# A change to a kernel

A Trainium2 kernel in raw Bass. Each change is traced through the code before it is run; then its result is given, and at the end why.

## The inputs

From the reference program:

~~~python
D_MODEL = 1024
BATCH = 1
SEQ = 1024
DEPTH = 1
N_ATTN_HEADS = 8
HEAD_DIM = 64
ATTN_WIDTH = N_ATTN_HEADS * HEAD_DIM
CONV_GROUPS = 8
CONV_WIDTH = 512
CONV_K = 3
D_FF = 4 * D_MODEL
PLE_DIM = 256
Q_BLOCK = 128
EPS = 1e-6
SPLIT_SIZES = (ATTN_WIDTH, ATTN_WIDTH, ATTN_WIDTH, CONV_WIDTH, CONV_WIDTH, CONV_WIDTH, D_MODEL, D_MODEL)
SPLIT_POINTS = tuple(int(v) for v in np.cumsum(SPLIT_SIZES)[:-1])
D_IN = sum(SPLIT_SIZES)
DEPTH_2 = 2
N_MEM = 256
BLOCK_Q = 128
MIX_WIDTH = D_MODEL
MEM_WIDTH = D_MODEL // 4
MAIN_WIDTH = MIX_WIDTH - MEM_WIDTH
MEM_HEADS = 4
MEM_DIM = MEM_WIDTH // MEM_HEADS
MLA_V = 64
MLA_HEADS = MAIN_WIDTH // MLA_V
MLA_NOPE = 64
MLA_ROPE = 32
MLA_QK = MLA_NOPE + MLA_ROPE
Q_LORA = 384
KV_LORA = 256
ROPE_THETA = 10000.0
MAX_POS_OFFSET = 4096
FOX_DIM = 64
FOX_HEADS = MAIN_WIDTH // FOX_DIM
N_A = (DEPTH_2 + 1) // 2
N_B = DEPTH_2 // 2
A_IN = Q_LORA + KV_LORA + MLA_ROPE + MEM_WIDTH + MIX_WIDTH
_drawn_inputs = setup_inputs
def setup_inputs(seed=0):
    out = dict(first_inputs(seed))
    for name, value in second_inputs(seed + 1).items():
        if name != "x":
            out[name + "_2"] = value
    return out
def setup_inputs(seed=0):
    import zlib
    import numpy as np
    out = dict(_drawn_inputs(seed))
    spreads = {}
    factors = {'g_ple': 8.0,
     'norm_pre_2': 5.145,
     'norm_post_2': 7.744,
     'mem_norm_2': 8.0,
     'q_norm_a_2': 8.0,
     'kv_norm_a_2': 8.0}
    for name, (base, spread) in spreads.items():
        noise = np.random.default_rng([zlib.crc32(name.encode()), seed]).standard_normal(out[name].shape)
        drawn = base * np.exp(spread * noise) if base else spread * noise
        out[name] = __import__('jax').numpy.asarray(drawn.astype(out[name].dtype))
    for name, factor in factors.items():
        out[name] = (out[name] * factor).astype(out[name].dtype)
    return out
~~~

## The kernel

This version passes the check below. Parts that the changes do not touch are left out, as marked.

~~~python
from contextlib import ExitStack
import numpy as np
import concourse.bass as bass
from concourse import mybir
F32 = mybir.dt.float32
F32R = mybir.dt.float32r
I32 = mybir.dt.int32
ALU = mybir.AluOpType
ACT = mybir.ActivationFunctionType
AX = mybir.AxisListType
P = 128
S = 1024
D = 1024
KT = D // P
HALF = 512
N_MEM = 256
# ... lines 17 to 23 left out
MAIN_TILES = 6
# ... lines 25 to 52 left out
    def now(self, what):
        return self.counts.get(what if isinstance(what, str) else id(what), 0)
    def take(self, what, k=1):
        before = self.now(what)
        self.counts[what if isinstance(what, str) else id(what)] = before + k
        return before
    def next(self, what, k=1):
        return self.take(what, k) + k
def program(nc, wall, vecs, consts, xt, pt, memt, pos, spill_x, spill_o, spill_out, spill_gate, out):
# ... lines 62 to 70 left out
    id_r = sb("id_r", [P, P], F32R)
    neg_r = sb("neg_r", [P, 2, 256], F32R)
# ... lines 73 to 76 left out
    wh = sb("wh", [P, 2, KT, P], F32R)
    wl = sb("wl", [P, 2, KT, P], F32R)
# ... lines 79 to 87 left out
    hh = sb("hh", [P, KT, S], F32R)
    hl = sb("hl", [P, KT, S], F32R)
    small = sb("small", [P, 64], F32)
    rt, rs = (small[:, 0:8], small[:, 32:40]), small[:, 8:16]
    nm, rsum, rinv = (small[:, a:a + 4] for a in (20, 24, 28))
    region = nc.sbuf_base
    def at(unit, name, shape, dt, extra=0):
        with ExitStack() as s:
            if unit or extra:
                s.enter_context(nc.sbuf_tensor(name + "_below", [P, unit * UNIT // 4 + extra // 4], F32))
# ... lines 98 to 101 left out
    ident, ones = con[:, C_ID:C_ID + P], con[:, C_ONE:C_ONE + P]
# ... lines 103 to 107 left out
    pads = [(at(8 + 4 * i, f"qp_h{i}", [P, 2, S], F32R), at(10 + 4 * i, f"qp_l{i}", [P, 2, S], F32R)) for i in range(2)]
# ... lines 109 to 142 left out
    km_h = [at(18 + 2 * i, f"km_h{i}", [P, 2, N_MEM], F32R) for i in range(2)]
    km_l = [at(18 + 2 * i, f"km_l{i}", [P, 2, N_MEM], F32R, 2048) for i in range(2)]
    vm_h = [at(19 + 2 * i, f"vm_h{i}", [P, 2, 2 * P], F32R) for i in range(2)]
    vm_l = [at(19 + 2 * i, f"vm_l{i}", [P, 2, 2 * P], F32R, 2048) for i in range(2)]
    prob = [[at(16, "prob00", [P, S], F32), at(17, "prob01", [P, S], F32)],
            [at(22, "prob10", [P, S], F32), at(23, "prob11", [P, S], F32)]]
    pt_h = [at(24 + i, f"pt_h{i}", [P, HALF], F32R) for i in range(2)]
    pt_l = [at(24 + i, f"pt_l{i}", [P, HALF], F32R, 2048) for i in range(2)]
    ot, mem_ot = at(26, "ot", [P, S], F32), at(0, "mem_ot", [P, S], F32)
    a_row, cq_acc = at(26, "a_row", [P, S], F32), at(23, "cq_acc", [P, S], F32)
    cq_t, ckv_t = at(3, "cq_t", [P, 3, S], F32), at(6, "ckv_t", [P, 2, S], F32)
# ... lines 154 to 179 left out
    gt, gt_late = ([at(u + i, f"gt{u + i}", [P, S], F32) for i in range(2)] for u in (1, 16))
    go = [at(22 + i, f"go{i}", [P, S], F32) for i in range(4)]
    mem_o = [at(13 + i, f"mem_o{i}", [P, S], F32) for i in range(2)]
    ps = ctx.enter_context(nc.psum_tensor("ps", [P, 2, S], F32))
    aux = ctx.enter_context(nc.psum_tensor("aux", [P, 2, HALF], F32))
    row = aux[:, :, :].rearrange("p a b -> p (a b)")
    ob = ctx.enter_context(nc.psum_tensor("ob", [P, 2, HALF], F32))
# ... lines 187 to 189 left out
    ot_out, spill_done, end_out = map(sem, ("ot_out", "spill_done", "end_out"))
    w_high, w_split, slab_begun, work_done = map(sem, ("w_high", "w_split", "slab_begun", "work_done"))
    work_free = [sem(f"work_free{i}") for i in range(2)]
# ... lines 193 to 205 left out
    nm_ready, pn_ready, pt_done = map(sem, ("nm_ready", "pn_ready", "pt_done"))
    pth_ready, ptl_ready, oa_done, oa_taken = map(sem, ("pth_ready", "ptl_ready", "oa_done", "oa_taken"))
# ... lines 208 to 217 left out
    ms_done, ms_free = map(sem, ("ms_done", "ms_free"))
# ... lines 219 to 228 left out
    SB_UNITS = []
    for pair in range(SB_PAIRS):
        for chunk in range(2):
            for kb in range(4 * chunk + 3, -1, -1):
                first = min(max(kb * P - chunk * HALF, 0), HALF - 256)
# ... lines 234 to 238 left out
    def sb_piece(step):
        pair, u = divmod(step, NU // SB_PAIRS)
# ... lines 241 to 243 left out
            if 0 < pair < SB_PAIRS:
                return piece, a, b, pair, 4 * (pair - 1) + ("q", "k", "v", "vt").index(piece)
# ... lines 246 to 265 stand in the diff
    B_DVE_FIRST = {1: "ones", 5: "out q", 7: "ones v", 9: "out k", 10: "bias row low", 11: "key row", 12: "low q", 13: "out v",
                   16: "other key row"}
    B_DVE_LAST = {5: "log", 6: "scan", 7: "high", 8: "low", 9: "bias row", 10: "key base", 11: "bias", 13: "low k"}
    HEAD_TILES = [(c, kb, max(kb * P - c * HALF, 0)) for c in range(2) for kb in range(4 * c + 4)]
    N_HT = len(HEAD_TILES)
    AV_LAG, MLA_LEAD, FOX_LEAD = 2, 5, 5
# ... lines 272 to 292 left out
        pair, c = divmod(step + FOX_AHEAD, 2 * N_HT)
# ... lines 294 to 297 left out
        pair, j = divmod(step, 2 * N_HT)
# ... lines 299 to 303 left out
    def widths(keys):
        return [(0, min(keys, HALF))] + ([(HALF, keys)] if keys > HALF else [])
    LO, HI = slice(0, 64), slice(64, P)
    @block.sync
    def _(sp):
# ... lines 309 to 352 left out
    def _(pe):
        t = Tally()
        def work():
            w = t.take("work")
            if w >= 2:
                pe.wait_ge(work_free[w % 2], w // 2)
            return w, w % 2
        def evacuated(w):
            pe.wait_ge(work_free[w % 2], w // 2 + 1)
        def slab():
            s = t.take("slab")
            pe.wait_ge(w_split, s + 1)
            t.fresh = True
            return s % 2
# ... lines 367 to 381 left out
        def product(ks, rh, rl, n=S, ready=None, sl=None, read=None):
            sl = slab() if sl is None else sl
            w, slot = work()
            proj(slot, sl, ks, rh, rl, n, ready, read)
            return w
# ... lines 387 to 417 left out
        def transposes(src, n, slab_next=False):
# ... lines 419 to 432 left out
        def square_sums(k, ktiles, n, bank=0):
# ... lines 434 to 437 left out
        def tile_sums(ktiles, n, bank=0, slab_next=False):
# ... lines 439 to 449 left out
        def sums_so_far(ktiles, late, bank=0):
# ... lines 451 to 455 left out
        def late_sum(k, bank=0):
# ... lines 457 to 562 left out
        two_products(hh, hl, ready, begun=False)
        for piece in ("v", "vt"):
# ... lines 565 to 570 left out
        for step in range(NU + 3):
# ... lines 572 to 604 left out
        norm_row(S, slab_next=True)
# ... lines 606 to 629 left out
        pe.matmul(ob[:, 1, 0:8], zero_r[:, :].bitcast(F32), ones[:, 0:8], start=True, stop=True,
                  skip_group_check=True).then_inc(slab_begun, 1)
        two_products(hh, hl, with_late_sums(norm_tiles(KT)), between=lambda: norm_row(S), lead=3)
        for m in range(2, KT):
            product(range(KT), hh, hl, ready=(lambda i: norm_row(N_MEM) if i == 5 else None) if m == 4 else None,
                    read=gate_tile if m == KT - 1 else None)
            if m == 2:
                pe.wait_ge(macc_ready, 1)
                clear_sums(1)
                column_sums(m_acc, N_MEM, 1).then_inc(mstat_done, 1)
        mready, ready = norm_tiles(KT), norm_tiles(KT)
        product(range(KT), hh, hl, ready=with_late_sums(ready))
        product(range(KT), hh, hl, ready=lambda i: norm_row(S) if i == 1 else None)
        def memory_product(ready=None):
            return product(range(KT), m_h, m_l, n=N_MEM, ready=ready)
        def memory_turned(ws):
            for j in range(2):
                evacuated(ws[j])
# ... lines 648 to 650 left out
        ws = [memory_product() for _ in range(2)]
        memory_product()
# ... lines 653 to 772 stand in the diff
        def output(two):
            ready = from_split(KT)
            if two:
                two_products(y_h, y_l, ready, order=A_ORDER)
            for m in range(2 if two else 0, KT):
# ... lines 778 to 786 stand in the diff
        tile_sums(2, S, 1, slab_next=True)
        state = {}
        assert w6 % 2 == LATENT
        neg_q = neg_r[:, 0, 0:P]
        def latent_product(sl, ks, first, last, rh, rl, at_k):
            for k in ks:
                for j, (lw, r) in enumerate(((wh, rh), (wh, rl), (wl, rh))):
                    for a in (0, HALF):
                        m = pe.matmul(ps[:, LATENT, a:a + HALF], lw[:, sl, k, :], r[:, k - at_k, a:a + HALF],
                                      start=(k == first and j == 0), stop=(k == last and j == 2))
                        if t.fresh:
                            m.then_inc(slab_begun, 1)
# ... lines 799 to 825 left out
        def softmax(heads, mx, max_operands, max_ready, parts, parts_ready, value_operands, value_ready, dgs):
            T, M, G = t.take("tiles", heads * N_HT), t.take("maxima", 8 * heads), t.take("sums", 2 * heads)
            def maximum(h, i):
                n, keys = 8 * h + i, (i + 1) * P
                if n > 0:
                    pe.wait_ge(mx_free, M + n)
                if i == 0:
                    max_ready(h)
                q, k = max_operands(h)
                for a, b in widths(keys):
                    pe.matmul(ps[:, mx, a:b], q[:, i * P:(i + 1) * P], k[:, a:b], start=True, stop=(b < keys),
                              skip_group_check=True)
                pe.matmul(ps[:, mx, keys - P:keys], id_r[:, :], neg_q, start=False, stop=True,
                          skip_group_check=True).then_inc(mx_done, 1)
            def scores(u):
                h, i = divmod(u, N_HT)
                c, kb, n0 = HEAD_TILES[i]
                if u >= 2:
                    pe.wait_ge(ph_ready, T + u - 1)
                if i == 0:
                    parts_ready(h)
                if kb == 0:
                    pe.wait_ge(dg_ready, M + 8 * h + 4 * c + 4)
                st = aux[:, u % 2, n0:HALF]
                for j, (k, q) in enumerate(parts(h)):
                    pe.matmul(st, k[:, kb * P:(kb + 1) * P], q[:, c * HALF + n0:(c + 1) * HALF],
                              start=(j == 0), stop=False, skip_group_check=True)
                m = pe.matmul(st, ones_r[:, :], dgs[:, c, n0:HALF], start=False, stop=(kb < 4 * c), skip_group_check=True)
                if kb >= 4 * c:
                    m = pe.matmul(aux[:, u % 2, n0:n0 + P], neg_q, id_r[:, :], start=False, stop=True,
                                  skip_group_check=True)
                m.then_inc(st_done, 1)
            def values(u):
                h, i = divmod(u, N_HT)
                c, kb, n0 = HEAD_TILES[i]
                g, last = 2 * h + c, kb == 4 * c + 3
                if i == 0:
                    value_ready(h)
                if kb == 0 and g >= 2:
                    pe.wait_ge(ot_made, G + g - 1)
                pe.wait_ge(ph_ready, T + u + 1)
                ph, pl = px_h[u % 4][:, n0:HALF], px_l[u % 4][:, n0:HALF]
                v_ones, v_low = value_operands(h, kb)
                pe.matmul(ob[:, g % 2, n0:HALF], v_ones, ph, start=(kb == 0), stop=False, skip_group_check=True)
                pe.matmul(ob[0:64, g % 2, n0:HALF], v_low, ph, start=False, stop=False, skip_group_check=True)
                pe.wait_ge(pl_ready, T + u + 1)
                pe.matmul(ob[:, g % 2, n0:HALF], v_ones, pl, start=False, stop=last,
                          skip_group_check=True).then_inc(at_done, 1)
# ... lines 874 to 880 left out
        maximum, scores, values = softmax(
            MLA_HEADS, MLA_MAX, lambda h: (qa[h % 2][0], ka[h % 2][0]), latent_max_ready,
            lambda h: [(ka[h % 2][a], qa[h % 2][b]) for a, b in ((0, 0), (0, 1), (1, 0))], latent_parts_ready,
            lambda h, kb: (v1[h % 2][:, kb, :], vl[h % 2][:, kb, :]), lambda h: pe.wait_ge(vl_ready, h + 1), dg)
# ... lines 885 to 900 left out
        w7, slot = work()
        t.fresh = False
        last_gate(sl, slot, range(5))
        latent_kv(0)
        t.fresh = True
# ... lines 906 to 908 left out
        for step in range(-MLA_LEAD, 0):
            maximum(*maximum_of(step, MLA_LEAD, MLA_HEADS))
        for step in range(MLA_HEADS * N_HT + AV_LAG):
# ... lines 912 to 947 left out
        two_products(hh, hl, with_late_sums(norm_tiles(KT), 4), between=lambda: norm_row(S))
# ... lines 949 to 952 left out
        heads = 2 * FOX_PAIRS
# ... lines 954 to 960 left out
        maximum, scores, values = softmax(
            heads, FOX_MAX, lambda h: (fqb[h % 2], fkb[h % 2]), fox_max_ready,
            lambda h: [(fkb[h % 2], fqb[h % 2]), (fkx[h % 2], fqx[h % 2])], fox_parts_ready,
            lambda h, kb: (fv1[h % 2][:, kb, :], fvl[:, h % 2, kb, :]), lambda h: pe.wait_ge(fvl_ready, h + 1), fdg)
        for step in range(-FOX_AHEAD, heads * N_HT + AV_LAG):
# ... lines 966 to 984 left out
    def _(act):
        t = Tally()
        def work():
            w = t.take("work")
            act.wait_ge(work_done, w + 1)
            return w, w % 2
        def skip(n=1):
            t.take("work", n)
        def evacuated(w):
            act.wait_ge(work_free[w % 2], w // 2 + 1)
        def chain(ins):
            ins.then_inc(act_chain, 1)
            act.wait_ge(act_chain, t.next(act_chain))
        def copy(out_, in_, scale=1.0):
            return act.activation(out_, in_, ACT.Copy, scale=scale)
        def take_out(dst, func=ACT.Copy, n=S, **kw):
# ... lines 1001 to 1003 left out
        def square(src, n=S):
# ... lines 1005 to 1008 left out
        def roots(n, d, bank=0, late=0):
            act.wait_ge(sq_used, t.now(sq_used) - late)
            act.activation(rt[bank][:, 0:n // P], ob[:, bank, 0:n // P], ACT.Sqrt, bias=ccol(C_EPS), scale=1.0 / d).then_inc(rt_ready, 1)
        def norm_stats(src, ktiles, n, d, ready=None):
# ... lines 1013 to 1021 left out
        def norm_tiles(ktiles, n, dst, between=None, tmp=nt):
# ... lines 1023 to 1049 left out
        for piece in ("q", "k", "v", "vt"):
            w, slot = work()
            sb_take(piece, 0, slot, work_free[slot])
        for step in range(NU + 4):
# ... lines 1054 to 1204 left out
        def q_high(i):
            w = t.take("work")
            evacuated(w)
            copy(pads[i][0][LO, 0, :], q_f[i][LO, 0, :])
            copy(pads[i][0][HI, 1, :], q_f[i][HI, 1, :]).then_inc(high_ready, 1)
# ... lines 1210 to 1219 left out
        def turned_out(layer, j):
            w, slot = work()
            copy(vm_h[layer][:, :, j * P:(j + 1) * P], ps[:, slot, 0:N_MEM].rearrange("p (k f) -> p k f", k=2)).then_inc(high_ready, 1)
# ... lines 1223 to 1239 left out
        slab_high(7)
        keys_out(1, 1)
        values_out(0)
# ... lines 1243 to 1309 stand in the diff
                    exponential(step, 0)
# ... lines 1311 to 1321 stand in the diff
                    act.wait_ge(oa_done, o + 1)
                    if c == 0 and h == 2:
                        act.wait_ge(ot_out, t.now(ot_out))
                    copy(ot[(LO, HI)[h % 2], c * 256:(c + 1) * 256], ob[0:64, o % 2, 0:256]).then_inc(oa_taken, 1)
                    if c == 3 and h % 2 == 1:
# ... lines 1327 to 1332 stand in the diff
            act.dma_start(gate_t[:, 0:KT - 1, :], spill_gate.rearrange("k p s -> p k s")[:, 0:KT - 1, :]).then_inc(gate_in, 16)
        def residual():
            act.wait_ge(spill_done, spilled[0])
            act.dma_start(xold_t[:, :, :], spill_x).then_inc(xold_in, 16)
        def gates_of_b():
            barrier(act, t, act_end)
            act.wait_ge(ot_out, t.now(ot_out))
            base = t.take(tile_ready, KT)
            def fetch(m):
                act.dma_start(go[m % 4][:, :], spill_out[m]).then_inc(out_in[m % 4], 16)
            for m in range(4):
                fetch(m)
            for m in range(KT):
                last = t.take("work")
                evacuated(last)
# ... lines 1348 to 1352 left out
            act.wait_ge(work_done, last + 1)
        def output():
            residual()
            for m in range(KT):
# ... lines 1357 to 1363 stand in the diff
        square(ckv_t[:, 0, :])
        w5 = t.take("work")
        skip()
        act.wait_ge(table_ready, 1)
        act.activation(trig[HI, :], ang[1][HI, :], ACT.Sin).then_inc(sin_ready, 1)
        roots(S, 384, 0, late=1)
        square(ckv_t[:, 1, :])
        act.wait_ge(ot_out, 32)
# ... lines 1372 to 1399 left out
        parts = {2: latent_q_nope, 3: latent_q_high, 4: latent_kv, 5: latent_k_high, 6: latent_v_high}
        def softmax(heads, lead, dgs, sums):
            T, M, G = t.take("tiles", heads * N_HT), t.take("maxima", 8 * heads), t.take("sums", 2 * heads)
            def diagonal(h, i):
# ... lines 1404 to 1407 left out
                act.activation(dgs[:, i // 4, i % 4 * P:(i % 4 + 1) * P], ident, ACT.Identity,
                               scale=nm[:, n % 4:n % 4 + 1]).then_inc(dg_ready, 1)
# ... lines 1410 to 1466 left out
        tile, _ = softmax(MLA_HEADS, MLA_LEAD, dg, inv)
# ... lines 1468 to 1470 left out
        for step in range(-MLA_LEAD, MLA_HEADS * N_HT + AV_LAG + 5):
# ... lines 1472 to 1484 left out
        for q in pads:
            for part in q:
                copy(part[HI, 0, :], con[HI, 0:S], 0.0)
                last = copy(part[LO, 1, :], con[LO, 0:S], 0.0)
# ... lines 1489 to 1504 left out
        def fox_high(what, h):
            pair, rows = h // 2, (LO, HI)[h % 2]
# ... lines 1507 to 1514 left out
            if what == "q":
                copy(fqb[h % 2][rows, :], fqr[rows, :]).then_inc(fq_ready, 1)
            else:
                copy(fkb[h % 2][rows, :], fkr[rows, :]).then_inc(fk_ready, 1)
        fox_start = {}
        def forget(what):
            if what == "shift":
                evacuated(fox_start["f"])
                chain(act.activation(fx[:, :], fx[:, :], ACT.Identity, bias=vcol(V_BF)))
            elif what == "abs":
                chain(act.activation(fe[:, :], fx[:, :], ACT.Abs))
            elif what == "exp":
                chain(act.activation(fe[:, :], fe[:, :], ACT.Exp, scale=-1.0))
            elif what == "ln":
                act.activation(fe[:, :], fe[:, :], ACT.Ln, bias=ccol(C_ONE), scale=1.0).then_inc(ln_ready, 1)
            elif what == "vt":
# ... lines 1531 to 1538 stand in the diff
            if piece == "vt":
                fox_out(piece, pair)
# ... lines 1541 to 1547 left out
    def _(dve):
        t = Tally()
        def work():
            w = t.take("work")
            dve.wait_ge(work_done, w + 1)
            return w, w % 2
        def skip(n=1):
            t.take("work", n)
        def evacuated(w):
            dve.wait_ge(work_free[w % 2], w // 2 + 1)
# ... lines 1558 to 1560 left out
        def chain(ins):
            dve.wait_ge(dve_chain, link(ins))
        def low(dst, src, hi):
            return dve.tensor_tensor(dst, src, hi.bitcast(F32), ALU.subtract)
# ... lines 1565 to 1567 left out
        def norm_row(n, bank=0):
# ... lines 1569 to 1571 left out
        def square_adder(ktiles, late=1, last=None):
            first = t.take("sq", ktiles)
# ... lines 1574 to 1590 left out
        def norm_tiles(src, ktiles, n, gain, hi, lo, between=None, tmp=nt):
# ... lines 1592 to 1603 left out
        def norm(src, ktiles, n, gain, hi, lo, bank=0):
            norm_row(n, bank)
            norm_tiles(src, ktiles, n, gain, hi, lo)
        def update(ysrc, xsrc, dst, gain, ready=upd_ready, low_part=None, squares=None):
# ... lines 1608 to 1635 left out
        for dst, c in ((tri_r, C_TRI), (rest_r, C_REST), (id_r, C_ID)):
# ... lines 1637 to 1659 left out
        for piece in ("q", "k", "v", "vt"):
            w, slot = work()
            sb_take(piece, 0, slot, work_free[slot])
        for step in range(NU + 4):
# ... lines 1664 to 1751 left out
        update(y_t, x_t, x_t, V_POST, low_part=low_part, squares=square_adder(KT, 4))
# ... lines 1753 to 1790 left out
        update(y_t, x_t, x_t, V_POSTMLP, low_part=ple_low, squares=square_adder(KT, 2))
# ... lines 1792 to 1863 left out
        skip(2)
# ... lines 1865 to 1868 left out
        slab_low(7)
        keys_out(1, 1)
# ... lines 1871 to 1909 stand in the diff
            scaled_out(gate_t[:, m, :] if m == KT - 1 else tiles[m % 2][:, :])
# ... lines 1911 to 1952 stand in the diff
            for m in range(KT):
                w, slot = work()
# ... lines 1955 to 1957 left out
                dve.tensor_tensor(g, ps[:, slot, :], f_row[:, :], ALU.mult).then_inc(work_free[slot], 1)
# ... lines 1959 to 1961 left out
                dve.wait_ge(high_ready, t.next(high_ready))
                low(y_l[:, m, :], g, y_h[:, m, :]).then_inc(tile_split, 1)
# ... lines 1964 to 1975 left out
        def rope(slot, dst):
            chain(dve.tensor_tensor(dst[64:96, :], ps[64:96, slot, :], trig[64:96, :], ALU.mult))
# ... lines 1978 to 1984 stand in the diff
        a0, a1, a2 = (a[HI, :] for a in ang)
        chain(dve.tensor_copy(a0, posi[HI, :]))
        chain(dve.tensor_scalar(a1, a0, ccol(C_INV, HI), None, ALU.mult))
        chain(dve.tensor_scalar(a2, a1, 1.0 / (2 * np.pi), None, ALU.mult))
        chain(dve.tensor_scalar(a2, a2, ccol(C_OFF, HI), None, ALU.add))
        chain(dve.tensor_scalar(a2, a2, 12582912.0, None, ALU.add))
        chain(dve.tensor_scalar(a2, a2, -12582912.0, None, ALU.add))
        turn = 2 * np.pi
        c1 = 6.28125
        c2 = float(np.float32(np.round((turn - c1) * 2 ** 21) / 2 ** 21))
# ... lines 1995 to 2000 left out
        w, slot = work()
        chain(dve.tensor_tensor(ps[HI, slot, :], ps[HI, slot, :], a_row[HI, :], ALU.mult))
        dve.wait_ge(sin_ready, t.next(sin_ready))
# ... lines 2004 to 2028 left out
        parts = {2: latent_rope, 4: latent_q_low, 6: latent_k_low, 7: latent_v_low}
        def softmax(heads, lead, mx, sums, ot_free):
            T, M, G = t.take("tiles", heads * N_HT), t.take("maxima", 8 * heads), t.take("sums", 2 * heads)
            def maximum(h, i):
                n = 8 * h + i
                dve.wait_ge(mx_done, M + n + 1)
                if n >= 4:
                    dve.wait_ge(dg_ready, M + n - 3)
                dve.tensor_reduce(nm[:, n % 4:n % 4 + 1], ps[:, mx, 0:(i + 1) * P], AX.X, ALU.max, negate=True).then_inc(mx_free, 1)
# ... lines 2038 to 2085 left out
        for step in range(-MLA_LEAD, MLA_HEADS * N_HT + AV_LAG + 2):
# ... lines 2087 to 2109 left out
        w, slot = work()
# ... lines 2111 to 2151 left out
        def fox_low(what, h):
            pair, rows, other = h // 2, (LO, HI)[h % 2], (HI, LO)[h % 2]
# ... lines 2154 to 2158 left out
            elif what == "q":
                dve.wait_ge(fq_ready, h + 1)
                dve.tensor_copy(fqx[h % 2][rows, :], fqb[h % 2][rows, :].bitcast(F32))
                low(fqx[h % 2][other, :], fqr[rows, :], fqb[h % 2][rows, :]).then_inc(fqx_ready, 1)
            elif what == "k":
                dve.wait_ge(fk_ready, h + 1)
                dve.tensor_copy(fkx[h % 2][other, :], fkb[h % 2][rows, :].bitcast(F32))
                low(fkx[h % 2][rows, :], fkr[rows, :], fkb[h % 2][rows, :]).then_inc(fkx_ready, 1)
# ... lines 2167 to 2170 left out
        def fox_out(piece, pair, by_row=f_row):
            dve.wait_ge(fpiece_done, fox_number(piece, pair) + 1)
            if piece == "q":
                dve.wait_ge(fqx_ready, 2 * pair)
                out_ = dve.scalar_tensor_tensor(out=fqr[:, :], in0=ps[:, FOX_SLOT, :], scalar=SCALE_64, in1=by_row[:, :],
                                                op0=ALU.mult, op1=ALU.mult)
            else:
                if piece == "k":
                    dve.wait_ge(fkx_ready, 2 * pair)
# ... lines 2180 to 2186 stand in the diff
            if step == -5:
                chain(dve.tensor_copy(f_row[:, :], b_row[:, :]))
            elif step == -4:
                fox_low("v", 0)
            elif step == -3:
# ... lines 2192 to 2214 left out
    for pair in range(SB_PAIRS):
# ... lines 2216 to 2233 left out
    for layer in range(2):
# ... lines 2235 to 2250 left out
    for pair in range(FOX_PAIRS):
# ... lines 2252 to 2267 left out
    before = i[:, None] < i[None, :]
# ... lines 2269 to 2276 left out
    for qi in range(2):
# ... lines 2278 to 2290 left out
def kernel(**inputs):
# ... lines 2292 to 2309 left out
    args = [nc.dram_tensor(n, v.shape, mybir.dt.from_np(v.dtype), kind="ExternalInput").ap() for n, v in arrays.items()]
    args.append(nc.dram_tensor("spill_x", [P, KT, S], F32).ap())
    args.append(nc.dram_tensor("spill_o", [SB_PAIRS, P, 2, S], F32).ap())
    args.append(nc.dram_tensor("spill_out", [KT, P, S], F32).ap())
    args.append(nc.dram_tensor("spill_gate", [KT, P, S], F32).ap())
    args.append(nc.dram_tensor("out_t", [D, S], F32, kind="ExternalOutput").ap())
# ... lines 2316 to 2318 left out
~~~

## The check

Each version is built for the chip and then run in the instruction-level simulator with its race detector on. The run must end, and the outputs must be finite and agree with the reference within bounds. A version can fail by a data race, a semaphore race, a deadlock, NaN or inf, wrong values, a read of memory that it has not written, or a refusal by the build. The simulator fills memory that was never written with NaN and refuses most reads of bytes that still belong to an earlier tile.

## Change 1, to the kernel above

~~~diff
--- before.py
+++ after.py
@@ -246,20 +246,13 @@
         return None, 0, 0, 0, 0
     def first_of_chunk(u):
         return SB_UNITS[u][2] == 4 * SB_UNITS[u][1] + 3
-    def attention_steps(heads, pieces):
-        table, group = pieces
-        steps = []
-        for n in range(4 * heads + 1):
-            h, c = divmod(n, 4)
-            following = h // group + 1
-            if group == heads:
-                piece = table.get(n)
-            else:
-                piece = table.get((h % group, c)) if following * group < heads else None
-            steps.append((n if n < 4 * heads else None, n - 1 if n > 0 else None, piece, following))
-        return steps
-    MEMORY = ({i + 2: piece for i, piece in enumerate(["cq0", "cq1", "cq2", "ckv0", "ckv1"] + [f"gate{m}" for m in range(5)])}, 4)
-    MEM_STEPS, MEM_SLOT, FOX_SLOT = 16, 0, 1
+    MEM_STEPS, MEM_SLOT, MEM_TURN, FOX_SLOT = 16, 0, 1, 1
+    A_PIECES = ["cq0", "cq1", "cq2", "ckv0", "ckv1"] + [f"gate{m}" for m in range(5)]
+    A_UNITS = len(A_PIECES) * KT // MEM_STEPS
+    def a_units(step):
+        return [divmod(u, KT) for u in range(A_UNITS * step, A_UNITS * (step + 1))] if step < MEM_STEPS else []
+    def a_pieces(step):
+        return [A_PIECES[p] for p, k in a_units(step) if k == KT - 1]
     B_PARTS = {1 + 4 * i + j: (piece, 2 * j, 2 * j + 2) for i, piece in enumerate(("q", "k", "v")) for j in range(4)}
     B_PARTS[14] = ("vt", 0, 8)
     B_ACT = {1: "shift", 2: "abs", 3: "exp", 4: "ln", 9: "q", 10: "k", 15: "vt", 16: "v"}
@@ -653,120 +646,75 @@
         memory_turned(ws)
         memory_product()
         memory_turned([memory_product() for _ in range(2)])
-        def attend(heads, pieces, project, q_of, k_of, v_of, rows, keys_of, causal, bias=None):
-            def scores(n, qi):
-                h, c = divmod(n, 4)
-                keys = keys_of(c)
-                w, slot = work()
+        def mem_scores(layer, n, dst):
+            h, c = divmod(n, 4)
+            if n > 0:
+                pe.wait_ge(ms_free, 2 * (MEM_STEPS * layer + n))
+            for qi in range(2):
                 q0 = c * 256 + qi * P
-                q, k = q_of(h), k_of(h)
-                parts = [(q[0], k[0], rows), (q[0], k[1], rows), (q[1], k[0], rows)]
-                parts = [(l[0:rows, q0:q0 + P], r, n_rows) for l, r, n_rows in parts]
-                if bias:
-                    if qi == 0:
-                        pe.wait_ge(ahead_ready, t.next(ahead_ready))
-                    parts.append((bias[0][:, q0:q0 + P], bias[1], P))
-                for a, b in widths(keys):
-                    masked = causal and b == keys
-                    for j, (l, r, n_rows) in enumerate(parts):
-                        m = pe.matmul(ps[:, slot, a:b], l, r[0:n_rows, a:b], start=(j == 0),
-                                      stop=(j == len(parts) - 1 and not masked), skip_group_check=True)
-                    if masked:
-                        m = pe.matmul(ps[:, slot, b - 256:b], id_r[:, :], neg_r[:, qi, :], start=False, stop=True,
-                                      skip_group_check=True)
-                m.then_inc(work_done, 1)
-            def turn(n, j):
-                if j == 0:
-                    pe.wait_ge(pn_ready, t.next(pn_ready, 2))
-                g = t.take("pt")
-                if g >= 2:
-                    pe.wait_ge(ptl_ready, g - 1)
-                for kbl in range(2):
-                    for qi in range(2):
-                        kb = 2 * j + kbl
-                        m = pe.transpose(aux[:, g % 2, kbl * 256 + qi * P:kbl * 256 + (qi + 1) * P],
-                                         prob[n % 2][qi][:, kb * P:(kb + 1) * P], ident)
-                m.then_inc(pt_done, 1)
-                return g
-            def values(n, g, j):
-                h, c = divmod(n, 4)
-                o = t.now("oa")
-                if j == 0:
-                    if o >= 2:
-                        pe.wait_ge(oa_taken, o - 1)
-                pe.wait_ge(ptl_ready, g + 1)
-                last = j == keys_of(c) // 256 - 1
-                for kbl in range(2):
-                    kb = 2 * j + kbl
-                    for i, (l, r) in enumerate(((0, pt_h), (1, pt_h), (0, pt_l))):
-                        m = pe.matmul(ob[0:64, o % 2, 0:256], v_of(h, kb)[l], r[g % 2][:, kbl * 256:(kbl + 1) * 256],
-                                      start=(kb == 0 and i == 0), stop=(last and kbl == 1 and i == 2), skip_group_check=True)
-                if last:
-                    t.take("oa")
-                    m.then_inc(oa_done, 1)
-            for now, before, piece, following in attention_steps(heads, pieces):
-                groups = keys_of(before % 4) // 256 if before is not None else 0
-                turned = []
-                if now == 0:
-                    for w in (t.now("work") - 1, t.now("work") - 2):
-                        evacuated(w)
-                for i in range(2):
-                    if now is not None:
-                        scores(now, i)
-                    if i < groups:
-                        turned.append(turn(before, i))
-                if piece:
-                    project(piece, following)
-                for j in range(groups):
-                    values(before, turned[j], j)
-                    if j + 2 < groups:
-                        turned.append(turn(before, j + 2))
-        def memory_attention():
-            attend(4, MEMORY, lambda piece, group: product(range(KT), hh, hl),
-                   lambda h: [q[:, h % 2, :] for q in pads[h // 2]], lambda h: (km_h[0][:, h // 2, :], km_l[0][:, h // 2, :]),
-                   lambda h, kb: (vm_h[0][:, kb, h * 64:h * 64 + 64], vm_l[0][:, kb, h * 64:h * 64 + 64]),
-                   P, lambda c: N_MEM, False)
+                (qh, ql), (kh, kl) = [q[:, h % 2, q0:q0 + P] for q in pads[h // 2]], (km_h[layer], km_l[layer])
+                for j, (l, r) in enumerate(((qh, kh), (qh, kl), (ql, kh))):
+                    m = pe.matmul(dst[:, qi * N_MEM:(qi + 1) * N_MEM], l, r[:, h // 2, :], start=(j == 0), stop=(j == 2),
+                                  skip_group_check=True)
+            m.then_inc(ms_done, 1)
+        def mem_turn(n):
+            pe.wait_ge(pn_ready, t.next(pn_ready, 2))
+            g = t.take("pt")
+            if g >= 1:
+                pe.wait_ge(ptl_ready, g)
+            for kb in range(2):
+                for qi in range(2):
+                    m = pe.transpose(aux[:, MEM_TURN, kb * 256 + qi * P:kb * 256 + (qi + 1) * P],
+                                     prob[n % 2][qi][:, kb * P:(kb + 1) * P], ident)
+            m.then_inc(pt_done, 1)
+            return g
+        def mem_values(layer, n, g):
+            h, o = n // 4, t.take("oa")
+            if o >= 2:
+                pe.wait_ge(oa_taken, o - 1)
+            pe.wait_ge(ptl_ready, g + 1)
+            for kb in range(2):
+                vh, vl_ = [v[layer][:, kb, h * 64:h * 64 + 64] for v in (vm_h, vm_l)]
+                for i, (l, r) in enumerate(((vh, pt_h), (vl_, pt_h), (vh, pt_l))):
+                    m = pe.matmul(ob[0:64, o % 2, 0:256], l, r[g % 2][:, kb * 256:(kb + 1) * 256],
+                                  start=(kb == 0 and i == 0), stop=(kb == 1 and i == 2), skip_group_check=True)
+            m.then_inc(oa_done, 1)
+        def memory_attention_beside_latent():
+            def unit(p, k):
+                if k == 0:
+                    t.a_slab = slab()
+                    t.a_slot = work()[1]
+                for j, (lw, r) in enumerate(((wh, hh), (wh, hl), (wl, hh))):
+                    for a in (0, HALF):
+                        m = pe.matmul(ps[:, t.a_slot, a:a + HALF], lw[:, t.a_slab, k, :], r[:, k, a:a + HALF],
+                                      start=(k == 0 and j == 0), stop=(k == KT - 1 and j == 2))
+                        if t.fresh:
+                            m.then_inc(slab_begun, 1)
+                            t.fresh = False
+                if k == KT - 1:
+                    m.then_inc(work_done, 1)
+            for step in range(MEM_STEPS + 1):
+                units = a_units(step)
+                if step < MEM_STEPS:
+                    mem_scores(0, step, aux[:, 0, :])
+                for u in units[:2]:
+                    unit(*u)
+                if step > 0:
+                    g = mem_turn(step - 1)
+                for u in units[2:]:
+                    unit(*u)
+                if step > 0:
+                    mem_values(0, step - 1, g)
         def memory_attention_beside_fox():
-            def scores(n):
-                h, c = divmod(n, 4)
-                for qi in range(2):
-                    if n > 0:
-                        pe.wait_ge(ms_free, 2 * n - 1 + qi)
-                    q0 = c * 256 + qi * P
-                    (qh, ql), (kh, kl) = [q[:, h % 2, q0:q0 + P] for q in pads[h // 2]], (km_h[1], km_l[1])
-                    for j, (l, r) in enumerate(((qh, kh), (qh, kl), (ql, kh))):
-                        m = pe.matmul(ps[:, MEM_SLOT, qi * HALF:qi * HALF + N_MEM], l, r[:, h // 2, :], start=(j == 0), stop=(j == 2),
-                                      skip_group_check=True)
-                    m.then_inc(ms_done, 1)
-            def turn(n):
-                pe.wait_ge(pn_ready, t.next(pn_ready, 2))
-                g = t.take("pt")
-                pe.wait_ge(ptl_ready, g - 1)
-                for kb in range(2):
-                    for qi in range(2):
-                        m = pe.transpose(aux[:, g % 2, kb * 256 + qi * P:kb * 256 + (qi + 1) * P],
-                                         prob[n % 2][qi][:, kb * P:(kb + 1) * P], ident)
-                m.then_inc(pt_done, 1)
-                return g
-            def values(n, g):
-                h, o = n // 4, t.take("oa")
-                pe.wait_ge(oa_taken, o - 1)
-                pe.wait_ge(ptl_ready, g + 1)
-                for kb in range(2):
-                    vh, vl_ = [v[1][:, kb, h * 64:h * 64 + 64] for v in (vm_h, vm_l)]
-                    for i, (l, r) in enumerate(((vh, pt_h), (vl_, pt_h), (vh, pt_l))):
-                        m = pe.matmul(ob[0:64, o % 2, 0:256], l, r[g % 2][:, kb * 256:(kb + 1) * 256],
-                                      start=(kb == 0 and i == 0), stop=(kb == 1 and i == 2), skip_group_check=True)
-                m.then_inc(oa_done, 1)
             for step in range(MEM_STEPS + 1):
                 if step < MEM_STEPS:
-                    scores(step)
+                    mem_scores(1, step, ps[:, MEM_SLOT, 0:HALF])
                 if step > 0:
-                    g = turn(step - 1)
+                    g = mem_turn(step - 1)
                 if step in B_PARTS:
                     fox_part(*B_PARTS[step], 0)
                 if step > 0:
-                    values(step - 1, g)
+                    mem_values(1, step - 1, g)
         def gates():
             for m in range(KT):
                 product(range(KT), hh, hl)
@@ -778,9 +726,10 @@
                 product(range(KT), y_h, y_l, ready=ready if m == 0 else None)
             tile_sums(KT, S)
             norm_row(S, slab_next=two)
-        memory_attention()
+        memory_attention_beside_latent()
         product(range(KT), hh, hl)
         product(range(KT), hh, hl)
+        pe.wait_ge(oa_taken, t.now("oa"))
         tile_sums(3, S, 0)
         readyq, readykv = norm_tiles(3), norm_tiles(2)
         w6 = product(range(KT), hh, hl, ready=lambda i: norm_row(S) if i == 1 else None)
@@ -1243,67 +1192,18 @@
         values_out(1)
         turned_out(1, 0)
         turned_out(1, 1)
-        def attend(heads, pieces, project, keys_of, tile_of, ot):
-            def turned():
-                g = t.take("pt")
-                act.wait_ge(pt_done, g + 1)
-                copy(pt_h[g % 2][:, :], aux[:, g % 2, :]).then_inc(pth_ready, 1)
-            for now, before, piece, following in attention_steps(heads, pieces):
-                groups = keys_of(before % 4) // 256 if before is not None else 0
-                for i in range(2):
-                    if i < groups:
-                        turned()
-                    if now is not None:
-                        keys = keys_of(now % 4)
-                        w = t.take("work")
-                        j = (2 * now + i) % 4
-                        act.wait_ge(nm_ready, t.next(nm_ready))
-                        act.activation(prob[now % 2][i][:, 0:keys], ps[:, w % 2, 0:keys], ACT.Exp, bias=nm[:, j:j + 1],
-                                       scale=1.0, accum_out=rsum[:, j:j + 1]).then_inc(work_free[w % 2], 1)
-                if piece:
-                    project(piece, following)
-                for _ in range(2, groups):
-                    turned()
-                if before is not None:
-                    h, c = divmod(before, 4)
-                    rows = (LO, HI)[h % 2]
-                    o = t.take("oa")
-                    act.wait_ge(oa_done, o + 1)
-                    if c == 0 and h % 2 == 0:
-                        if t.now(ot_out) > 0:
-                            act.wait_ge(ot_out, t.now(ot_out))
-                    copy(ot[rows, c * 256:(c + 1) * 256], ob[0:64, o % 2, 0:256]).then_inc(oa_taken, 1)
-                    if c == 3 and h % 2 == 1:
-                        act.wait_ge(oa_taken, t.now("oa"))
-                        act.dma_start(spill_out[tile_of(h // 2)], ot[:, :]).then_inc(ot_out, 16)
-                        t.take(ot_out, 16)
         def gate_with_silu(m, w, dst):
             evacuated(w)
             act.activation(dst, dst, ACT.Silu).then_inc(silu_ready, 1)
             if m < KT - 1:
                 act.wait_ge(silu_ready, m + 1)
                 act.dma_start(spill_gate[m], dst).then_inc(gate_out[m % 2], 16)
-        def memory_attention():
-            gate_works = {}
-            def piece_out(piece, group):
-                if piece.startswith("c"):
-                    skip()
-                else:
-                    m = int(piece[4:])
-                    gate_works[m] = t.take("work")
-                    if m > 0:
-                        gate_with_silu(m - 1, gate_works[m - 1], gt[(m - 1) % 2][:, :])
-                        act.preload_act_table_set("natural_log_exp_and_others")
-            attend(4, MEMORY, piece_out, lambda c: N_MEM, lambda pair: MAIN_TILES + pair, mem_ot)
-            gate_with_silu(4, gate_works[4], gt[0][:, :])
-        def memory_attention_beside_fox(extra):
-            q_high(0)
-            q_high(1)
-            extra["f"] = t.take("work")
+        def memory_attention(layer, src, ot, extra):
             def exponential(n, i):
                 j = (2 * n + i) % 4
-                act.wait_ge(nm_ready, t.next(nm_ready))
-                act.activation(prob[n % 2][i][:, 0:N_MEM], ps[:, MEM_SLOT, i * HALF:i * HALF + N_MEM], ACT.Exp, bias=nm[:, j:j + 1],
+                if i == 0:
+                    act.wait_ge(nm_ready, t.next(nm_ready))
+                act.activation(prob[n % 2][i][:, 0:N_MEM], src[:, i * N_MEM:(i + 1) * N_MEM], ACT.Exp, bias=nm[:, j:j + 1],
                                scale=1.0, accum_out=rsum[:, j:j + 1]).then_inc(ms_free, 1)
             for step in range(MEM_STEPS + 1):
                 if step < MEM_STEPS:
@@ -1311,11 +1211,10 @@
                 if step > 0:
                     g = t.take("pt")
                     act.wait_ge(pt_done, g + 1)
-                    copy(pt_h[g % 2][:, :], aux[:, g % 2, :]).then_inc(pth_ready, 1)
+                    copy(pt_h[g % 2][:, :], aux[:, MEM_TURN, :]).then_inc(pth_ready, 1)
                 if step < MEM_STEPS:
                     exponential(step, 1)
-                if step in B_ACT:
-                    extra["do"](B_ACT[step])
+                extra(step)
                 if step > 0:
                     h, c = divmod(step - 1, 4)
                     o = t.take("oa")
@@ -1327,6 +1226,20 @@
                         act.wait_ge(oa_taken, t.now("oa"))
                         act.dma_start(spill_out[MAIN_TILES + h // 2], ot[:, :]).then_inc(ot_out, 16)
                         t.take(ot_out, 16)
+        def memory_attention_beside_latent():
+            gate_works = {}
+            def pieces_out(step):
+                for piece in a_pieces(step):
+                    if piece.startswith("c"):
+                        skip()
+                        continue
+                    m = int(piece[4:])
+                    gate_works[m] = t.take("work")
+                    if m > 0:
+                        gate_with_silu(m - 1, gate_works[m - 1], gt[(m - 1) % 2][:, :])
+                        act.preload_act_table_set("natural_log_exp_and_others")
+            memory_attention(0, aux[:, 0, :], mem_ot, pieces_out)
+            gate_with_silu(4, gate_works[4], gt[0][:, :])
         def gates_from_dram():
             act.wait_ge(gate_out[0], 16 * 4)
             act.wait_ge(gate_out[1], 16 * 3)
@@ -1357,7 +1270,7 @@
                 take_out_with_square(z_t[:, m, :])
             roots(S, D)
         act.wait_ge(spill_done, spilled[0])
-        memory_attention()
+        memory_attention_beside_latent()
         act.dma_start(posi[HI, :], pos.partition_broadcast(64)).then_inc(pos_in, 16)
         for k in range(3):
             square(cq_t[:, k, :])
@@ -1531,8 +1444,11 @@
                 fox_out("vt", 0)
             else:
                 fox_high(what, 0)
-        fox_start["do"] = forget
-        memory_attention_beside_fox(fox_start)
+        q_high(0)
+        q_high(1)
+        fox_start["f"] = t.take("work")
+        memory_attention(1, ps[:, MEM_SLOT, 0:HALF], ot,
+                         lambda step: forget(B_ACT[step]) if step in B_ACT else None)
         for step in range(-FOX_AHEAD, 2 * FOX_PAIRS * N_HT + AV_LAG + 5):
             fox_tile(step)
             piece, pair = fox_step(step, FOX_OUT)
@@ -1871,39 +1787,6 @@
         skip(2)
         turned_out(1, 0)
         turned_out(1, 1)
-        def attend(heads, pieces, project, keys_of):
-            def maximum(n, qi):
-                w, slot = work()
-                i = (2 * n + qi) % 4
-                dve.tensor_reduce(nm[:, i:i + 1], ps[:, slot, 0:keys_of(n % 4)], AX.X, ALU.max, negate=True).then_inc(nm_ready, 1)
-                return w
-            def normed(n, qi, w):
-                i = (2 * n + qi) % 4
-                evacuated(w)
-                chain(dve.reciprocal(rinv[:, i:i + 1], rsum[:, i:i + 1]))
-                p = prob[n % 2][qi][:, 0:keys_of(n % 4)]
-                dve.tensor_scalar(p, p, rinv[:, i:i + 1], None, ALU.mult).then_inc(pn_ready, 1)
-            def turned():
-                g = t.take("pt")
-                dve.wait_ge(pth_ready, t.next(pth_ready))
-                low(pt_l[g % 2][:, :], aux[:, g % 2, :], pt_h[g % 2][:, :]).then_inc(ptl_ready, 1)
-            for now, before, piece, following in attention_steps(heads, pieces):
-                groups = keys_of(before % 4) // 256 if before is not None else 0
-                ws = []
-                for i in range(2):
-                    if now is not None:
-                        ws.append(maximum(now, i))
-                    if i < groups:
-                        turned()
-                for i in range(2):
-                    if now is not None:
-                        normed(now, i, ws[i])
-                    if i + 2 < groups and not piece:
-                        turned()
-                if piece:
-                    project(piece, following)
-                    for _ in range(2, groups):
-                        turned()
         def gate_scaled(m, tiles=gt):
             if 2 <= m < KT - 1:
                 dve.wait_ge(gate_out[m % 2], 16 * (m // 2))
@@ -1911,42 +1794,39 @@
         def scaled_out(dst):
             w, slot = work()
             dve.tensor_tensor(dst, ps[:, slot, :], a_row[:, :], ALU.mult).then_inc(work_free[slot], 1)
-        def memory_attention():
-            def piece_out(piece, group):
-                if piece.startswith("cq"):
-                    scaled_out(cq_t[:, int(piece[2:]), :])
-                elif piece.startswith("ckv"):
-                    scaled_out(ckv_t[:, int(piece[3:]), :])
-                else:
-                    gate_scaled(int(piece[4:]))
-            attend(4, MEMORY, piece_out, lambda c: N_MEM)
-        def memory_attention_beside_fox(extra):
-            def maximum(n, qi):
-                i = 2 * n + qi
-                dve.wait_ge(ms_done, i + 1)
-                dve.tensor_reduce(nm[:, i % 4:i % 4 + 1], ps[:, MEM_SLOT, qi * HALF:qi * HALF + N_MEM], AX.X, ALU.max,
+        def memory_attention(layer, src, first, last):
+            def maxima(n):
+                dve.wait_ge(ms_done, MEM_STEPS * layer + n + 1)
+                dve.tensor_reduce(nm[:, 2 * n % 4:2 * n % 4 + 2], src.rearrange("p (q k) -> p q k", q=2), AX.X, ALU.max,
                                   negate=True).then_inc(nm_ready, 1)
             def normed(n, qi):
                 i = 2 * n + qi
-                dve.wait_ge(ms_free, i + 1)
+                dve.wait_ge(ms_free, 2 * MEM_STEPS * layer + i + 1)
                 chain(dve.reciprocal(rinv[:, i % 4:i % 4 + 1], rsum[:, i % 4:i % 4 + 1]))
                 p = prob[n % 2][qi][:, 0:N_MEM]
                 dve.tensor_scalar(p, p, rinv[:, i % 4:i % 4 + 1], None, ALU.mult).then_inc(pn_ready, 1)
             for step in range(MEM_STEPS + 1):
                 if step < MEM_STEPS:
-                    maximum(step, 0)
-                    maximum(step, 1)
-                if step in B_DVE_FIRST:
-                    extra(B_DVE_FIRST[step])
+                    maxima(step)
+                first(step)
                 if step > 0:
                     g = t.take("pt")
                     dve.wait_ge(pth_ready, t.next(pth_ready))
-                    low(pt_l[g % 2][:, :], aux[:, g % 2, :], pt_h[g % 2][:, :]).then_inc(ptl_ready, 1)
+                    low(pt_l[g % 2][:, :], aux[:, MEM_TURN, :], pt_h[g % 2][:, :]).then_inc(ptl_ready, 1)
                 if step < MEM_STEPS:
                     normed(step, 0)
                     normed(step, 1)
-                if step in B_DVE_LAST:
-                    extra(B_DVE_LAST[step])
+                last(step)
+        def memory_attention_beside_latent():
+            def pieces_out(step):
+                for piece in a_pieces(step):
+                    if piece.startswith("cq"):
+                        scaled_out(cq_t[:, int(piece[2:]), :])
+                    elif piece.startswith("ckv"):
+                        scaled_out(ckv_t[:, int(piece[3:]), :])
+                    else:
+                        gate_scaled(int(piece[4:]))
+            memory_attention(0, aux[:, 0, :], lambda step: None, pieces_out)
         def gates_of_b():
             barrier(dve, t, dve_end)
             tiles = 2 * KT
@@ -1978,7 +1858,7 @@
             chain(dve.tensor_tensor(ps[64:96, slot, :], ps[96:P, slot, :], trig[96:P, :], ALU.mult))
             return dve.tensor_tensor(dst[64:96, :], ps[64:96, slot, :], dst[64:96, :], ALU.add)
         dve.wait_ge(spill_done, 16)
-        memory_attention()
+        memory_attention_beside_latent()
         add_squares(3)
         t.take("sq", 2)
         dve.wait_ge(pos_in, 16)
@@ -2180,7 +2060,9 @@
                 dst = fkr if piece == "k" else fvt
                 out_ = dve.tensor_tensor(dst[:, :], ps[:, FOX_SLOT, :], by_row[:, :], ALU.mult)
             out_.then_inc(fpiece_free, 1)
-        memory_attention_beside_fox(forget)
+        memory_attention(1, ps[:, MEM_SLOT, 0:HALF],
+                         lambda step: forget(B_DVE_FIRST[step]) if step in B_DVE_FIRST else None,
+                         lambda step: forget(B_DVE_LAST[step]) if step in B_DVE_LAST else None)
         dve.wait_ge(oa_done, 2 * MEM_STEPS)
         for step in range(-FOX_AHEAD, 2 * FOX_PAIRS * N_HT + AV_LAG + 2):
             fox_tile(step)
~~~

### Trace

1. Hunks in the diff's order.
- Constants: `attention_steps` and `MEMORY` go. `MEM_TURN = 1`, `A_PIECES` (10), `A_UNITS = 10*8//16 = 5`, `a_units` and `a_pieces` come.
- PE: `attend` goes. `mem_scores`, `mem_turn`, `mem_values` serve both layers. Layer 0 scores move from `ps` work slots to `aux[:, 0, :]`, turns go to `aux[:, 1, :]`, and projections are cut into units.
- PE tail: `pe.wait_ge(oa_taken, t.now("oa"))` comes before `tile_sums(3, S, 0)`.
- ACT: one `memory_attention(layer, src, ot, extra)`, with `nm_ready` waited once per step.
- ACT tail: layer 1 takes `q_high` and the "f" work outside the function.
- DVE: one reduce over both halves writes two `nm` columns. `ms_done` and `ms_free` gain layer offsets, and turns are read from `aux` bank 1.

2. Unit arithmetic. Step 0 gives units 0..4, all piece 0. Step 1 gives 5..9, which ends piece 0 at unit 7 and starts piece 1 at unit 8. Step 15 gives 75..79 and ends gate4. Pieces end in steps 1, 3, 4, 6, 7, 9, 11, 12, 14, 15, so each step ends at most one. Step 16 has no units. ACT and DVE call `a_pieces(step)` in the same order as PE takes works, so the tallies match.

3. Work parity. The old layer 0 took 32 score works plus 10 pieces; the new one takes 10. The loss of 32 is even, so slots keep their parity and `assert w6 % 2 == LATENT` is unaffected. Each piece's `work_free` comes from `scaled_out`/`gate_scaled`, one increment per work. ACT takes the number through `skip()` or `t.take("work")`.

4. Slab signalling. `unit` calls `slab()` at k == 0, which sets `t.fresh = True`. The first matmul increments `slab_begun` and clears it. PE matmuls complete in program order, so the previous slab's reads are over by then. `work_done` sits on the last matmul of k = 7. `start` is true for j = 0 of k = 0 in both banks of the slot. The groups opened in between are in `aux` and `ob`, so no bank bits of `ps` are cleared.

5. Score bank. Do two `start=True` groups in one bank damage each other? The qi = 0 group is closed before qi = 1 starts. The second start clears bits, not data, and nothing accumulates into the first half afterwards. `ms_done` is incremented once, after both. DVE waits for n + 1 (layer 0) or 16 + n + 1 (layer 1), matching one increment per step.

6. Reuse of the score bank. `exponential` increments `ms_free` twice per step. PE at n = 1 waits for 2, at n = 15 for 30, and in layer 1 at n = 1 for 34. ACT reads after `nm_ready`, and the DVE reduce that gives it is the only DVE read of that bank. ACT and DVE therefore do not meet there. In layer 1 both halves now lie in one `ps` bank, but a single reduce precedes both exponentials, which closes the collision question.

7. Reduce operands. `src.rearrange("p (q k) -> p q k", q=2)` is [128, 2, 256]; reducing X gives [128, 2], the shape of `nm[:, 0:2]` or `nm[:, 2:4]`. It is one PSUM input with an SBUF output, legal on the Vector engine. Column 2n%4 + i equals ACT's j = (2n+i)%4. Before columns are rewritten at n, `normed(n-1)` has waited for `ms_free` 2n, so the exponentials of n-2 have read them.

8. `rsum`. At n = 2 ACT rewrites column 0. Its `nm_ready` wait for 3 is met by a reduce issued after the chained reciprocal of n = 0, so the read is complete.

9. Turn bank. Turn g waits `ptl_ready >= g`, so the low of g-1, itself after ACT's copy through `pth_ready`, is done. Layer 1 starts at g = 16 and waits for 16. DVE's `low` of step s-1 and ACT's copy both name `MEM_TURN`. ACT's `exponential(s, 1)` may run beside DVE's `low`, but in different banks.

10. `pt_h`, `pt_l`, `prob`. ACT writes `pt_h[g % 2]` after `pt_done` g+1. Turn g is issued after `mem_values` g-2, and matmuls complete in order. `prob[n % 2]` is rewritten after ACT waited in step n-1 for the turn of n-2.

11. Removed waits: the two `evacuated` calls before scores 0. What did they guard? The last two works are `turned_out(1, 0)` and `(1, 1)`, which fill `vm_h[1]`/`vm_l[1]`, operands of layer 1 only. Before these, `memory_turned` waits `evacuated(ws[j])` for the two layer 1 value products. Layer 0's `km`, `vm` and `pads` belong to earlier works; their split lines are partly left out. The turned results sit in `ps`, and scores 0 writes `aux`, so no bank is overwritten. The units' `work()` calls still wait on those slots.

12. Does scores 0 hit an older reader of `aux`? The norm rows lie in `aux`, and their values are consumed before the query and memory products can be finished, works that PE has already waited on. The reading lines are left out; the printed order leaves no open reader.

13. Deadlock trial at step s. PE: scores(s), two units, turn(s-1), three units, values(s-1). Turn needs `pn_ready` from DVE step s-1. DVE step s-1 ends in a piece that PE finished in its own step s-1. A piece p starting at unit 8p needs piece p-2, ended at unit 8p-9, at least one step earlier. ACT's `gate_with_silu(m-1)` waits for a DVE evacuation in an earlier step. `gate_scaled(m)` needs the spill of m-2, issued at piece m-1. No cycle forms.

14. `oa`. o = 0..15, with `oa_taken >= o-1` from o = 2, guards `ob[:, o % 2]`. The new wait for 16 before `tile_sums(3, S, 0)` is met by ACT's step 16. In layer 0, `ot_out` at h = 0 is unwaited, but no output had been sent: the later `act.wait_ge(ot_out, 32)` counts only the two of this layer. At h = 2 it waits for 16.

15. After layer 0, `norm_row(S)` writes both `aux` banks. PE has waited `ptl_ready` 16, whose DVE producer follows `normed(15, 1)` and its wait on `ms_free` 32. Both banks are drained. `cq_acc` shares `prob11`'s unit, and DVE reaches it after that `low`, hence after `pt_done`.

16. Layer 1 extras: `q_high(0)`, `q_high(1)` and the "f" work keep their order. The lambdas keep the "first" and "last" positions. `dve.wait_ge(oa_done, 32)` equals 16 + 16.

17. Weighing. No fault is found. The riskiest new access is the unguarded first write of `aux[:, 0, :]` with its early reads of `km`, closed by `evacuated(ws[j])` in the last `memory_turned`. What remains is in left-out lines, such as sync waits that might count works. The forecast is that the version passes.

Verdict before the run: it passes the check (chance of passing: 85 in 100).

### Result

The version passed the check. It also gave the right result on a Trainium2 chip.

## Why change 1 passed

A near version failed with a data race:

~~~text
PsumBankConflict: PSUM bank conflict (core 0): Activation READ(ob) and the earlier PE WRITE(ob) both use PSUM bank 6, partitions 0-31, and nothing orders them: the earlier instruction is PE instruction #7801 and engine Activation is only synchronized with PE instructions through #7798.
Prior Instruction I-8721 :  PE Matmult out=[dt.float32@ob_set+256:[[1024, 128], [1, 256]]] in=[dt.float32r@km_h0_set:[[512, 128], [1, 256]], dt.float32r@qp_l0_set+512:[[2048, 128], [1, 128]]] start_tensor_calc=False stop_tensor_calc=True tile_size=(128, 128) tile_position=(0, 0)  update:S[ms_done]++1
[cut]
~~~

From that version to this one (the hunks that bear on the fault; 3 others are left out):

~~~diff
--- before.py
+++ after.py
@@ -247,5 +247,5 @@
     def first_of_chunk(u):
         return SB_UNITS[u][2] == 4 * SB_UNITS[u][1] + 3
-    MEM_STEPS, MEM_SLOT, FOX_SLOT = 16, 0, 1
+    MEM_STEPS, MEM_SLOT, MEM_TURN, FOX_SLOT = 16, 0, 1, 1
     A_PIECES = ["cq0", "cq1", "cq2", "ckv0", "ckv1"] + [f"gate{m}" for m in range(5)]
     A_UNITS = len(A_PIECES) * KT // MEM_STEPS
@@ -649,20 +649,21 @@
         def mem_scores(layer, n, dst):
             h, c = divmod(n, 4)
+            if n > 0:
+                pe.wait_ge(ms_free, 2 * (MEM_STEPS * layer + n))
             for qi in range(2):
-                if n > 0:
-                    pe.wait_ge(ms_free, 2 * (MEM_STEPS * layer + n - 1) + qi + 1)
                 q0 = c * 256 + qi * P
                 (qh, ql), (kh, kl) = [q[:, h % 2, q0:q0 + P] for q in pads[h // 2]], (km_h[layer], km_l[layer])
                 for j, (l, r) in enumerate(((qh, kh), (qh, kl), (ql, kh))):
-                    m = pe.matmul(dst(qi), l, r[:, h // 2, :], start=(j == 0), stop=(j == 2), skip_group_check=True)
-                m.then_inc(ms_done, 1)
+                    m = pe.matmul(dst[:, qi * N_MEM:(qi + 1) * N_MEM], l, r[:, h // 2, :], start=(j == 0), stop=(j == 2),
+                                  skip_group_check=True)
+            m.then_inc(ms_done, 1)
         def mem_turn(n):
             pe.wait_ge(pn_ready, t.next(pn_ready, 2))
             g = t.take("pt")
-            if g >= 2:
-                pe.wait_ge(ptl_ready, g - 1)
+            if g >= 1:
+                pe.wait_ge(ptl_ready, g)
             for kb in range(2):
                 for qi in range(2):
-                    m = pe.transpose(aux[:, g % 2, kb * 256 + qi * P:kb * 256 + (qi + 1) * P],
+                    m = pe.transpose(aux[:, MEM_TURN, kb * 256 + qi * P:kb * 256 + (qi + 1) * P],
                                      prob[n % 2][qi][:, kb * P:(kb + 1) * P], ident)
             m.then_inc(pt_done, 1)
@@ -696,5 +697,5 @@
                 units = a_units(step)
                 if step < MEM_STEPS:
-                    mem_scores(0, step, lambda qi: ob[:, qi, 256:HALF])
+                    mem_scores(0, step, aux[:, 0, :])
                 for u in units[:2]:
                     unit(*u)
@@ -1201,6 +1202,7 @@
             def exponential(n, i):
                 j = (2 * n + i) % 4
-                act.wait_ge(nm_ready, t.next(nm_ready))
-                act.activation(prob[n % 2][i][:, 0:N_MEM], src(i), ACT.Exp, bias=nm[:, j:j + 1],
+                if i == 0:
+                    act.wait_ge(nm_ready, t.next(nm_ready))
+                act.activation(prob[n % 2][i][:, 0:N_MEM], src[:, i * N_MEM:(i + 1) * N_MEM], ACT.Exp, bias=nm[:, j:j + 1],
                                scale=1.0, accum_out=rsum[:, j:j + 1]).then_inc(ms_free, 1)
             for step in range(MEM_STEPS + 1):
@@ -1210,5 +1212,5 @@
                     g = t.take("pt")
                     act.wait_ge(pt_done, g + 1)
-                    copy(pt_h[g % 2][:, :], aux[:, g % 2, :]).then_inc(pth_ready, 1)
+                    copy(pt_h[g % 2][:, :], aux[:, MEM_TURN, :]).then_inc(pth_ready, 1)
                 if step < MEM_STEPS:
                     exponential(step, 1)
@@ -1237,5 +1239,5 @@
                         gate_with_silu(m - 1, gate_works[m - 1], gt[(m - 1) % 2][:, :])
                         act.preload_act_table_set("natural_log_exp_and_others")
-            memory_attention(0, lambda i: ob[:, i, 256:HALF], mem_ot, pieces_out)
+            memory_attention(0, aux[:, 0, :], mem_ot, pieces_out)
             gate_with_silu(4, gate_works[4], gt[0][:, :])
         def gates_from_dram():
@@ -1794,8 +1796,8 @@
             dve.tensor_tensor(dst, ps[:, slot, :], a_row[:, :], ALU.mult).then_inc(work_free[slot], 1)
         def memory_attention(layer, src, first, last):
-            def maximum(n, qi):
-                i = 2 * n + qi
-                dve.wait_ge(ms_done, 2 * MEM_STEPS * layer + i + 1)
-                dve.tensor_reduce(nm[:, i % 4:i % 4 + 1], src(qi), AX.X, ALU.max, negate=True).then_inc(nm_ready, 1)
+            def maxima(n):
+                dve.wait_ge(ms_done, MEM_STEPS * layer + n + 1)
+                dve.tensor_reduce(nm[:, 2 * n % 4:2 * n % 4 + 2], src.rearrange("p (q k) -> p q k", q=2), AX.X, ALU.max,
+                                  negate=True).then_inc(nm_ready, 1)
             def normed(n, qi):
                 i = 2 * n + qi
@@ -1806,11 +1808,10 @@
             for step in range(MEM_STEPS + 1):
                 if step < MEM_STEPS:
-                    maximum(step, 0)
-                    maximum(step, 1)
+                    maxima(step)
                 first(step)
                 if step > 0:
                     g = t.take("pt")
                     dve.wait_ge(pth_ready, t.next(pth_ready))
-                    low(pt_l[g % 2][:, :], aux[:, g % 2, :], pt_h[g % 2][:, :]).then_inc(ptl_ready, 1)
+                    low(pt_l[g % 2][:, :], aux[:, MEM_TURN, :], pt_h[g % 2][:, :]).then_inc(ptl_ready, 1)
                 if step < MEM_STEPS:
                     normed(step, 0)
@@ -1826,5 +1827,5 @@
                     else:
                         gate_scaled(int(piece[4:]))
-            memory_attention(0, lambda i: ob[:, i, 256:HALF], lambda step: None, pieces_out)
+            memory_attention(0, aux[:, 0, :], lambda step: None, pieces_out)
         def gates_of_b():
             barrier(dve, t, dve_end)
~~~

The risky choice is where the memory scores go, because PE writes the next scores while ACT still drains other PSUM data. Here layer 0 scores fill `aux[:, 0, :]`. Apart from PE, its users are the DVE reduce and the ACT exponentials. PE writes the next scores only after `pe.wait_ge(ms_free, 2 * (MEM_STEPS * layer + n))`, and the reduce precedes both exponentials through `nm_ready`. Turns have `MEM_TURN` to themselves, guarded by `pe.wait_ge(ptl_ready, g)`. Value outputs stay in `ob`, guarded by `oa_taken`.

The near version wrote scores to `ob[:, qi, 256:HALF]`, the upper half of the banks whose lower half holds the values. The message names PE writing `ob_set+256` from `qp_l0_set+512`, that is n = 2, qi = 0. The `ms_free` wait there was 3, which covers `exponential(1, 0)` but not ACT's later copy of `ob[0:64, 0, 0:256]` for o = 0. The exponentials that read that bank are ordered with this write by `ms_free` or by `ms_done` and `nm_ready`, and the copies of later values come after a later `oa_done`, so that copy is the read named. Inside the loop `oa_taken` was waited on only in `mem_values`, and first at o = 2, in PE's step 3.

The columns are disjoint, yet the message reports a bank conflict. The Trainium skill's PSUM page gives the same rule: two engines must be kept apart by bank and quadrant, not by address.

The trace in hindsight. The forecast was right. Steps 6, 9 and 14 decided it: they give the guards of the score bank, the turn bank and the `ob` values. The weak point is step 17: `evacuated(ws[j])` waits on `work_free`, the counter of `ps` slots, and no printed line ties it to the older readers of `aux`. Step 12 rests on the left-out norm reading lines, as part of step 11 does on the `km` split lines, and step 13 does not see the slab waits. The pass in the simulator settles those doubts for the checker; the chip run gave the right result as well. The trace did not consider the scores sharing a bank with the value outputs, the danger the near version shows.

To carry over. When a matmul output is moved to another PSUM place so that steps can overlap, list every engine that touches any column of that bank, and check that the wait before the write covers the last of those accesses, not only those to its own columns.
